# A change to a kernel

A Trainium2 kernel in Tile for eight cores. Each change is traced through the code before it is run; then its result is given, and at the end why.

## The inputs

From the reference program:

~~~python
D_MODEL = 1024
BATCH = 1
SEQ = 256
DEPTH = 1
HEAD_DIM = 64
N_GROUPS = 4
GROUP_WIDTH = D_MODEL // N_GROUPS
H_FOX = GROUP_WIDTH // HEAD_DIM
H_DIFF = GROUP_WIDTH // HEAD_DIM
DIFF_QK_DIM = HEAD_DIM // 2
H_DSA = GROUP_WIDTH // HEAD_DIM
H_IDX = 4
D_IDX = 64
K_SEL_MAX = 256
CONV_CH = GROUP_WIDTH
CONV_WIDTH = 31
Q_BLOCK = 128
NUM_BUCKETS = 32
MAX_DISTANCE = 128
N_BIAS_HEADS = H_DIFF + H_DSA
N_EXPERTS = 32
TOP_K = 4
D_FF = D_MODEL
SWIGLU_LIMIT = 7.0
SWIGLU_ALPHA = 1.702
FORGET_BIAS_INIT = 4.0
DEEPNORM_ALPHA = (2 * DEPTH) ** 0.25
DEEPNORM_BETA = (8 * DEPTH) ** -0.25
LN_EPS = 1e-5
IN_WIDTHS = (GROUP_WIDTH, GROUP_WIDTH, GROUP_WIDTH, H_FOX,
             GROUP_WIDTH, GROUP_WIDTH, GROUP_WIDTH,
             GROUP_WIDTH, GROUP_WIDTH, GROUP_WIDTH, H_IDX * D_IDX, D_IDX, H_IDX,
             2 * CONV_CH)
N_IN = sum(IN_WIDTHS)
SPLIT_POINTS = tuple(sum(IN_WIDTHS[:i + 1]) for i in range(len(IN_WIDTHS) - 1))
V_SLOTS = (2, 6, 9)
F_SLOT = 3
~~~

The reference program's inputs, by name, type and shape, before any split over the cores:

~~~text
x: bfloat16 [1, 256, 1024]
rel_bias: bfloat16 [32, 8]
w_in: bfloat16 [1, 1024, 3144]
forget_b: bfloat16 [1, 4]
diff_lambda: bfloat16 [1, 4, 32]
diff_norm_g: bfloat16 [1, 64]
conv_w: bfloat16 [1, 31, 256]
conv_b: bfloat16 [1, 256]
conv_ln_g: bfloat16 [1, 256]
conv_ln_b: bfloat16 [1, 256]
w_out: bfloat16 [1, 1024, 1024]
ln1_g: bfloat16 [1, 1024]
ln1_b: bfloat16 [1, 1024]
router_w: bfloat16 [1, 1024, 32]
router_b: bfloat16 [1, 32]
w_gu: bfloat16 [1, 32, 1024, 2048]
b_gu: bfloat16 [1, 32, 2048]
w_down: bfloat16 [1, 32, 1024, 1024]
b_down: bfloat16 [1, 32, 1024]
ln2_g: bfloat16 [1, 1024]
ln2_b: bfloat16 [1, 1024]
~~~

## The kernel

This version passes the check below. Parts that the changes do not touch are left out, as marked.

~~~python
import math
import ml_dtypes
import numpy as np
import concourse.bass as bass
import concourse.tile as tile
from concourse import mybir
BF = mybir.dt.bfloat16
F32 = mybir.dt.float32
ALU = mybir.AluOpType
ACT = mybir.ActivationFunctionType
AX = mybir.AxisListType
GROUPS = [list(range(8))]
ALPHA = 2.0 ** 0.25
EPS = 1e-5
NEG = -1e30
NBF = ml_dtypes.bfloat16
FQ, FK, FV, FF = 0, 256, 512, 768
DQ, DK, DV = 772, 1028, 1284
SQ, SK, SV = 1540, 1796, 2052
IQ, IK, IW = 2308, 2564, 2628
CU = 2632
def input_shard_spec():
    c8 = ("core_a", "core_b", "hbm")
    return {
        "forget_b": (None, ("core_a", "core_b")),
        "conv_w": (None, None, c8),
        "conv_b": (None, c8),
        "w_out": (None, None, c8),
        "w_gu": (None, "core_a", None, ("core_b", "hbm")),
        "b_gu": (None, "core_a", ("core_b", "hbm")),
        "w_down": (None, "core_a", ("core_b", "hbm"), None),
        "b_down": (None, "core_a", None),
    }
def _bucket(dist):
    n = np.maximum(dist, 0)
    nf = np.maximum(n, 1).astype(np.float32)
    large = 16 + (np.log(nf / np.float32(16)) / np.float32(math.log(8.0)) * np.float32(16)).astype(np.int32)
    return np.where(n < 16, n, np.minimum(large, 31))
def _tables():
    ident = np.eye(128, dtype=np.float32)
    oh = np.zeros((2, 32, 512), np.float32)
    mask = np.zeros((2, 128, 256), np.float32)
    for b in range(2):
        j = np.arange(384)
        d = 128 * b + 127 - j
        bk = _bucket(d)
        ok = d >= 0
        oh[b, bk[ok], j[ok]] = 1.0
        oh[b, 0, j[~ok]] = 1.0
        mask[b] = NEG * (np.arange(256)[None, :] > 128 * b + 127 - np.arange(128)[:, None])
    rs = np.zeros((128, 2, 32), np.float32)
    for p in range(128):
        for w in range(2):
            rs[p, w, 16 * w + p % 16] = 1.0
    i4 = np.zeros((128, 32), np.float32)
    for p in range(128):
        i4[p, p % 32] = 1.0
    return ident, oh, mask, rs, i4
def kernel(tc: tile.TileContext, ins: dict, outs: list) -> None:
    nc = tc.nc
    out = outs[0]
    ident_np, oh_np, mask_np, rs_np, i4_np = _tables()
    consts = np.concatenate([ident_np, ident_np[:, ::-1], i4_np, rs_np.reshape(128, 64)], axis=1)
    t_const = nc.inline_tensor(consts.astype(NBF), name="t_const")
    t_oh = nc.inline_tensor(oh_np.astype(NBF), name="t_oh")
    t_mask = nc.inline_tensor(mask_np.astype(NBF), name="t_mask")
    bias_dram = nc.dram_tensor("bias_rows", [2, 512], BF)
    pid = nc.partition_id()
    h = pid // 2
    blk = pid % 2
    grp = pid // 4
    nc.scalar.preload_act_table_set("natural_log_exp_and_others")
    def rsqrt(o, i, bias):
        nc.scalar.activation(out=o, in_=i, func=ACT.Ln, bias=bias)
        nc.scalar.activation(out=o, in_=o, func=ACT.Exp, scale=-0.5)
    with tc.sbuf_pool(name="const", bufs=1) as cp, tc.sbuf_pool(name="wts", bufs=9) as wp:
        with tc.sbuf_pool(name="front", bufs=1) as fp:
            xs = fp.tile([128, 2, 1024], BF, name="xs")
            xv = ins["x"][0].rearrange("(u p) d -> p u d", p=128)
            nc.sync.dma_start(out=xs[:, 0, :], in_=xv[:, 0, :])
            ct = cp.tile([128, 352], BF, name="ct")
            nc.scalar.dma_start(out=ct[:], in_=t_const[:, :])
            ident, flip, i4 = ct[:, 0:128], ct[:, 128:256], ct[:, 256:288]
            rst = ct[:, 288:352].rearrange("p (w c) -> p w c", w=2)
            nc.sync.dma_start(out=xs[:, 1, :], in_=xv[:, 1, :])
            w_in = ins["w_in"][0].rearrange("(k p) c -> p k c", p=128)
            wi = fp.tile([128, 8, 324], BF, name="wi")
            nc.sync.dma_start(out=wi[:], in_=w_in[:, :, IQ:IQ + 324])
            oh = fp.tile([32, 512], BF, name="oh")
            nc.scalar.dma_start(out=oh[:], in_=t_oh[bass.ds(blk, 1), :, :].rearrange("o r c -> (o r) c"))
            rel = fp.tile([32, 2], BF, name="rel")
            nc.gpsimd.dma_start(out=rel[:].unsqueeze(2), in_=ins["rel_bias"].rearrange("b (t h) -> b t h", t=2)[:, :, bass.ds(h, 1)])
            mask = fp.tile([128, 256], BF, name="mask")
            nc.scalar.dma_start(out=mask[:], in_=t_mask[bass.ds(blk, 1), :, :].rearrange("o r c -> (o r) c"))
            wc = fp.tile([128, 8, 64], BF, name="wc")
            nc.sync.dma_start(out=wc[:, :, 0:32], in_=w_in[:, :, bass.ds(CU + pid * 32, 32)])
            nc.sync.dma_start(out=wc[:, :, 32:64], in_=w_in[:, :, bass.ds(CU + 256 + pid * 32, 32)])
            wh = fp.tile([128, 8, 9, 64], BF, name="wh")
            slots = [(8, DK), (7, DQ), (2, FK), (3, SK), (0, FQ), (1, SQ), (4, FV), (5, SV), (6, DV)]
            for n, (i, base) in enumerate(slots):
                nc.sync.dma_start(out=wh[:, :, i, :], in_=w_in[:, :, bass.ds(base + h * 64, 64)])
            cwr = fp.tile([32, 32], BF, name="cwr")
            nc.vector.memset(cwr[:], 0.0)
            nc.gpsimd.dma_start(out=cwr[0:31, :], in_=ins["conv_w"][0])
            wf = fp.tile([128, 8, 1], BF, name="wf")
            nc.gpsimd.dma_start(out=wf[:], in_=w_in[:, :, bass.ds(FF + h, 1)])
            cb = fp.tile([128, 32], BF, name="cb")
            nc.gpsimd.dma_start(out=cb[:], in_=ins["conv_b"][0:1, :].to_broadcast([128, 32]))
            fb = fp.tile([128, 1], BF, name="fb")
            nc.gpsimd.dma_start(out=fb[:], in_=ins["forget_b"][0:1, 0:1].to_broadcast([128, 1]))
            wo = fp.tile([64, 12, 128], BF, name="wo")
            nc.sync.dma_start(out=wo[:], in_=ins["w_out"][0][0:768, :].rearrange("(s p) c -> p s c", p=64))
            woc = fp.tile([128, 2, 128], BF, name="woc")
            nc.sync.dma_start(out=woc[:], in_=ins["w_out"][0][768:1024, :].rearrange("(s p) c -> p s c", p=128))
            wg_t, wd_t, pieces = [], [], []
            for e in range(16):
                a = wp.tile([128, 8, 512], BF, name="wg")
                d = wp.tile([128, 2, 1024], BF, name="wd")
                wg_t.append(a)
                wd_t.append(d)
            issued = []
            def sync_dep(i, on):
                tc.add_manual_dep(i.ins, on.ins.name, mybir.DependencyInfo(mybir.DependencyClass.Sync, mybir.DependencyReason.DATA), reason="weights queue")
            def load_weights(n, after=None):
                for _ in range(n):
                    j = len(issued)
                    e, part = j // 3, j % 3
                    if part < 2:
                        src = ins["w_gu"][0, e].rearrange("(k p) c -> p k c", p=128)[:, 4 * part:4 * part + 4, :]
                        dm = nc.sync.dma_start(out=wg_t[e][:, 4 * part:4 * part + 4, :], in_=src)
                    else:
                        dm = nc.sync.dma_start(out=wd_t[e][:], in_=ins["w_down"][0, e].rearrange("(k p) c -> p k c", p=128))
                    if j >= 3:
                        sync_dep(dm, issued[j - 3])
                    if after is not None:
                        sync_dep(dm, after)
                        after = None
                    issued.append(dm)
            load_weights(13)
            ut = fp.tile([128, 2, 256], F32, name="ut")
            nc.gpsimd.memset(ut[:], 1.0)
            nc.gpsimd.affine_select(out=ut[:], in_=ut[:], pattern=[[-128, 2], [1, 256]], compare_op=ALU.is_ge, fill=0.0, base=0, channel_multiplier=-1)
            ones = cp.tile([128, 128], BF, name="ones")
            nc.vector.memset(ones[:], 1.0)
            eps = cp.tile([128, 1], F32, name="eps")
            nc.vector.memset(eps[:], EPS)
            epsd = cp.tile([128, 1], F32, name="epsd")
            nc.vector.memset(epsd[:], 64 * EPS)
            onesf = cp.tile([128, 128], F32, name="onesf")
            nc.vector.memset(onesf[:], 1.0)
            ia = cp.tile([128, 2, 128], BF, name="ia")
            ah = float(np.float32(ALPHA / 8).astype(NBF))
            nc.vector.tensor_scalar(out=ia[:, 0, :], in0=ident, scalar1=ah, scalar2=None, op0=ALU.mult)
            nc.vector.tensor_scalar(out=ia[:, 1, :], in0=ident, scalar1=ALPHA / 8 - ah, scalar2=None, op0=ALU.mult)
            x1T = cp.tile([128, 8, 256], BF, name="x1T")
            with tc.psum_pool(name="pf", bufs=1) as pf:
                def ps(tag, shape, dt=F32, bufs=None):
                    return pf.tile(shape, dt, tag=tag, name=tag, bufs=bufs or 1)
                bps = ps("sm", [2, 512], bufs=2)
                nc.tensor.matmul(bps[:], rel[:], oh[:], start=True, stop=True)
                brow = fp.tile([2, 512], BF, name="brow")
                nc.vector.tensor_copy(out=brow[:], in_=bps[:])
                nc.gpsimd.dma_start(out=bias_dram[:, :], in_=brow[:])
                bias = []
                for i in range(2):
                    t = fp.tile([128, 256], BF, name=f"bias{i}")
                    nc.gpsimd.dma_start(out=t[:], in_=bass.AP(bias_dram, i * 512, [[1, 128], [1, 256]]))
                    bias.append(t)
                bias.append(mask)
                dl = fp.tile([128, 4, 32], BF, name="dl")
                nc.gpsimd.dma_start(out=dl[:], in_=ins["diff_lambda"][0:1, :, :].to_broadcast([128, 4, 32]))
                prow = fp.tile([32, 128], BF, name="prow")
# ... lines 173 to 175 left out
                lp2 = fp.tile([128, 2, 32], F32, name="lp2")
                nc.vector.tensor_tensor(out=lp2[:], in0=dl[:, 0::2, :], in1=dl[:, 1::2, :], op=ALU.mult)
                ls = fp.tile([128, 2], F32, name="ls")
                nc.vector.tensor_reduce(out=ls[:], in_=lp2[:], axis=AX.X, op=ALU.add)
                nc.scalar.activation(out=ls[:], in_=ls[:], func=ACT.Exp)
                nlam = fp.tile([128, 1], F32, name="nlam")
                nc.vector.scalar_tensor_tensor(out=nlam[:], in0=ls[:, 1:2], scalar=-0.2, in1=ls[:, 0:1], op0=ALU.add, op1=ALU.subtract)
                xT = fp.tile([128, 8, 256], BF, name="xT")
# ... lines 184 to 190 left out
                xq = fp.tile([128, 8, 128], BF, name="xq")
                nc.vector.tensor_copy(out=xq[:, :, ::-1], in_=xT[:, :, bass.ds(blk * 128, 128)])
                def proj(w, mov, m, n, tag="pj", bufs=2):
                    p = ps(tag, [m, n], bufs=bufs)
                    for k in range(8):
                        nc.tensor.matmul(p[:], w(k), mov(k), start=k == 0, stop=k == 7)
                    return p
                whf = wh[:].rearrange("p k s c -> p k (s c)")
                iqT = fp.tile([128, 2, 128], BF, name="iqT")
# ... lines 200 to 202 left out
                ikT = fp.tile([128, 256], BF, name="ikT")
# ... lines 204 to 208 left out
                iw = fp.tile([128, 4], F32, name="iw")
# ... lines 210 to 212 left out
                rel_s = fp.tile([128, 4, 256], F32, name="rel_s")
# ... lines 214 to 218 left out
                sco = fp.tile([128, 256], F32, name="sco")
# ... lines 220 to 222 left out
                m8 = fp.tile([128, 8], F32, name="m8")
# ... lines 224 to 226 left out
                sel = fp.tile([128, 256], BF, name="sel")
                nc.vector.tensor_scalar(out=sel[:], in0=sco[:], scalar1=-2.9e38, scalar2=NEG, op0=ALU.is_gt, op1=ALU.mult)
                p = proj(lambda k: wc[:, k, :], lambda k: xT[:, k, :], 64, 256)
                th = fp.tile([32, 256], F32, name="th")
                nc.vector.tensor_scalar(out=th[:], in0=p[32:64, :], scalar1=-40.0, scalar2=None, op0=ALU.max)
                nc.scalar.activation(out=th[:], in_=th[:], func=ACT.Exp, scale=-1.0)
                h4 = fp.tile([128, 28 + 256 + 4], BF, name="h4")
# ... lines 234 to 239 left out
                cl = fp.tile([128, 8, 32], BF, name="cl")
                cwp = ps("sm", [32, 32], BF, bufs=2)
                nc.tensor.transpose(cwp[:], cwr[:], ident[0:32, 0:32])
                cwt = fp.tile([128, 8], BF, name="cwt")
# ... lines 244 to 250 left out
                cps = ps("sm", [128, 2, 32], bufs=2)
# ... lines 252 to 255 left out
                cmine = fp.tile([128, 2, 32], BF, name="cmine")
                nc.vector.tensor_tensor(out=cmine[:], in0=cps[:], in1=cb[:].unsqueeze(1).to_broadcast([128, 2, 32]), op=ALU.add)
                call = fp.tile([128, 2, 256], BF, name="call")
# ... lines 259 to 261 left out
                rw = cp.tile([128, 8, 32], BF, name="rw")
                rwv = ins["router_w"][0].rearrange("(k p) e -> p k e", p=128)
                nc.gpsimd.dma_start(out=rw[:, :, 0:16], in_=rwv[:, :, bass.ds(grp * 16, 16)])
                nc.gpsimd.dma_start(out=rw[:, :, 16:32], in_=rwv[:, :, bass.ds(16 - grp * 16, 16)])
                rb = cp.tile([1, 32], BF, name="rb")
                nc.gpsimd.dma_start(out=rb[:, 0:16], in_=ins["router_b"][:, bass.ds(grp * 16, 16)])
                nc.gpsimd.dma_start(out=rb[:, 16:32], in_=ins["router_b"][:, bass.ds(16 - grp * 16, 16)])
                bgu = cp.tile([16, 512], BF, name="bgu")
                nc.gpsimd.dma_start(out=bgu[:], in_=ins["b_gu"][0])
                bdn = cp.tile([16, 1024], BF, name="bdn")
                nc.gpsimd.dma_start(out=bdn[:], in_=ins["b_down"][0])
                l2g = cp.tile([32, 1024], BF, name="l2g")
                l2b = cp.tile([32, 1024], BF, name="l2b")
                nc.gpsimd.dma_start(out=l2g[:], in_=ins["ln2_g"][0:1, :].to_broadcast([32, 1024]))
                nc.gpsimd.dma_start(out=l2b[:], in_=ins["ln2_b"][0:1, :].to_broadcast([32, 1024]))
                kT = fp.tile([128, 256], BF, name="kT")
                p = proj(lambda k: whf[:, k, 128:256], lambda k: xT[:, k, :], 128, 256)
                nc.scalar.copy(out=kT[:], in_=p[:])
                qT = fp.tile([128, 128], BF, name="qT")
                p = proj(lambda k: whf[:, k, 0:128], lambda k: xq[:, k, :], 128, 128)
                nc.scalar.activation(out=qT[:], in_=p[:], func=ACT.Copy, scale=0.125)
                dkT = fp.tile([64, 256], BF, name="dkT")
                p = proj(lambda k: wh[:, k, 8, :], lambda k: xT[:, k, :], 64, 256)
                nc.scalar.copy(out=dkT[:], in_=p[:])
                dqT = fp.tile([64, 128], BF, name="dqT")
                p = proj(lambda k: wh[:, k, 7, :], lambda k: xq[:, k, :], 64, 128)
                nc.scalar.activation(out=dqT[:], in_=p[:], func=ACT.Copy, scale=32 ** -0.5)
                v = fp.tile([128, 2, 3, 64], BF, name="v")
                ff = fp.tile([128, 2], F32, name="ff")
# ... lines 291 to 298 left out
                ab = fp.tile([128, 2], F32, name="ab")
# ... lines 300 to 302 left out
                sp = fp.tile([128, 2], F32, name="sp")
                nc.vector.tensor_scalar(out=sp[:], in0=ff[:], scalar1=-1.0, scalar2=0.0, op0=ALU.mult, op1=ALU.max)
                nc.vector.tensor_tensor(out=sp[:], in0=sp[:], in1=ab[:], op=ALU.add)
                spb = fp.tile([128, 2, 128], F32, name="spb")
                for u in range(2):
                    nc.vector.tensor_scalar(out=spb[:, u, :], in0=onesf[:], scalar1=sp[:, u:u + 1], scalar2=None, op0=ALU.mult)
                pp = ps("sm", [128, 32], BF, bufs=2)
                nc.tensor.transpose(pp[:], prow[:], ident[0:32, 0:32])
                prm = cp.tile([128, 32], F32, name="prm")
                nc.scalar.copy(out=prm[:], in_=pp[:])
                send = fp.tile([64, 3, 128], BF, name="send")
                def softmax_rows(s_ap, pname):
                    nm = fp.tile([128, 1], F32, name=pname + "m")
                    nc.vector.tensor_reduce(out=nm[:], in_=s_ap, axis=AX.X, op=ALU.max, negate=True)
                    pr = fp.tile([128, 256], BF, name=pname + "p")
                    sm = fp.tile([128, 1], F32, name=pname + "s")
                    nc.scalar.activation(out=pr[:], in_=s_ap, func=ACT.Exp, bias=nm[:], accum_out=sm[:])
                    rc = fp.tile([128, 1], F32, name=pname + "r")
                    nc.vector.reciprocal(out=rc[:], in_=sm[:])
                    return pr, rc
                def pv(pn, vi, name):
                    tp = ps("sm", [128, 2, 128], BF, bufs=2)
                    for u in range(2):
                        nc.tensor.transpose(tp[:, u, :], pn[:, u * 128:(u + 1) * 128], flip)
                    pT = fp.tile([128, 2, 128], BF, name=name + "T")
                    nc.scalar.copy(out=pT[:], in_=tp[:])
                    y = ps("pj", [64, 128], bufs=2)
                    for u in range(2):
                        nc.tensor.matmul(y[:], v[:, u, vi, :], pT[:, u, :], start=u == 0, stop=u == 1)
                    return y
                s = ps("sc", [128, 256], bufs=2)
# ... lines 334 to 343 left out
                    s = ps("sc", [128, 256], bufs=2)
# ... lines 345 to 351 left out
                pd = fp.tile([128, 256], BF, name="pd")
                nc.vector.scalar_tensor_tensor(out=pd[:], in0=p0[:], scalar=r0[:], in1=p1[:], op0=ALU.mult, op1=ALU.add)
                y = pv(pd, 2, "df")
                yd = fp.tile([64, 128], F32, name="yd")
                nc.scalar.copy(out=yd[:], in_=y[:])
                ysq = fp.tile([64, 128], BF, name="ysq")
# ... lines 358 to 360 left out
                rms = fp.tile([64, 128], F32, name="rms")
                rsqrt(rms[:], msq[:], epsd[0:64, :])
                dngf = fp.tile([64, 1], F32, name="dngf")
                nc.vector.tensor_scalar(out=dngf[:], in0=prm[0:64, 20:21], scalar1=6.4, scalar2=None, op0=ALU.mult)
                nc.vector.scalar_tensor_tensor(out=send[:, 1, :], in0=yd[:], scalar=dngf[:], in1=rms[:], op0=ALU.mult, op1=ALU.mult)
                s = ps("sc", [128, 256], bufs=2)
# ... lines 367 to 374 left out
                yall = fp.tile([64, 8, 3, 128], BF, name="yall")
# ... lines 376 to 378 left out
                xn = fp.tile([128, 2, 256], BF, name="xn")
                for u in range(2):
                    st = fp.tile([128, 6], F32, name=f"cst{u}")
                    nc.vector.bn_stats(out=st[:], in_=call[:, u, :])
                    mv = fp.tile([128, 2], F32, name=f"cmv{u}")
# ... lines 384 to 386 left out
                yc = fp.tile([128, 2, 256], BF, name="yc")
                for c in range(2):
                    tp = ps("sm", [128, 2, 128], BF, bufs=2)
                    for u in range(2):
                        nc.tensor.transpose(tp[:, u, :], xn[:, u, c * 128:(c + 1) * 128], ident)
                    lin = fp.tile([128, 256], F32, name=f"lin{c}")
                    nc.vector.tensor_scalar(out=lin[:], in0=tp[:].rearrange("p u c -> p (u c)"), scalar1=prm[:, 16 + c:17 + c], scalar2=prm[:, 18 + c:19 + c], op0=ALU.mult, op1=ALU.add)
                    tn = fp.tile([128, 256], F32, name=f"tn{c}")
# ... lines 395 to 399 left out
                load_weights(3, ysent)
                zp = ps("pj", [128, 2, 128], bufs=2)
                for u in range(2):
                    for c in range(2):
                        nc.tensor.matmul(zp[:, u, :], yc[:, c, u * 128:(u + 1) * 128], woc[:, c, :], start=c == 0, stop=False)
                    for n in range(12):
                        kind, hh = n // 4, n % 4
                        nc.tensor.matmul(zp[:, u, :], yall[:, 2 * hh + u, kind, :], wo[:, kind * 4 + hh, :], start=False, stop=n == 11)
                z = fp.tile([128, 2, 128], F32, name="z")
                zd = nc.vector.scalar_tensor_tensor(out=z[:], in0=xs[:, :, bass.ds(pid * 128, 128)], scalar=ALPHA, in1=zp[:], op0=ALU.mult, op1=ALU.add)
                zall = fp.tile([128, 2, 8, 128], F32, name="zall")
                with tc.collective(replica_groups=GROUPS, shared_outs=[zall[:]], sems=1) as cc:
                    cc.remote_dma_broadcast_einops(zall[:], z[:], remote_sem=cc.sems[0], repeat="R p u f -> S p u R f")
                    cc.wait_inc(cc.sems[0], 16, acquire=[zall[:]])
                load_weights(48 - len(issued), zd)
                xh = cp.tile([128, 2, 1024], BF, name="xh")
                for u in range(2):
                    st = fp.tile([128, 2, 6], F32, name=f"zst{u}")
                    for c in range(2):
                        nc.vector.bn_stats(out=st[:, c, :], in_=zall[:, u, 4 * c:4 * c + 4, :].rearrange("p r f -> p (r f)"))
                    mv = fp.tile([128, 2], F32, name=f"zmv{u}")
                    nc.vector.bn_aggr(out=mv[:], in_=st[:])
                    rsqrt(mv[:, 1:2], mv[:, 1:2], eps[:])
                    nc.vector.tensor_scalar(out=xh[:, u, :], in0=zall[:, u, :, :].rearrange("p r f -> p (r f)"), scalar1=mv[:, 0:1], scalar2=mv[:, 1:2], op0=ALU.subtract, op1=ALU.mult)
                for k in range(0, 8, 2):
                    tp = ps("big", [128, 2, 2, 128], BF, bufs=2)
                    for kk in range(2):
                        for u in range(2):
                            nc.tensor.transpose(tp[:, kk, u, :], xh[:, u, (k + kk) * 128:(k + kk + 1) * 128], ident)
                    for kk in range(2):
                        i, o = tp[:, kk, :, :].rearrange("p u c -> p (u c)"), x1T[:, k + kk, :]
                        if kk == 0:
                            nc.vector.tensor_scalar(out=o, in0=i, scalar1=prm[:, k:k + 1], scalar2=prm[:, 8 + k:9 + k], op0=ALU.mult, op1=ALU.add)
                        else:
                            nc.scalar.activation(out=o, in_=i, func=ACT.Identity, scale=prm[:, k + 1:k + 2], bias=prm[:, 9 + k:10 + k])
                gates = cp.tile([128, 2, 32], F32, name="gates")
                lgs = fp.tile([128, 2, 36], F32, name="lgs")
                nc.vector.memset(lgs[:], 3e38)
                for w in range(2):
                    lg = ps("sm", [128, 32], bufs=2)
                    for k in range(8):
                        nc.tensor.matmul(lg[:], x1T[:, k, w * 128:(w + 1) * 128], rw[:, k, :], start=k == 0, stop=False)
                    nc.tensor.matmul(lg[:], ones[0:1, :], rb[:], start=False, stop=True)
                    nc.vector.tensor_copy(out=lgs[:, w, 0:32], in_=lg[:])
                    t8 = fp.tile([128, 8], F32, name=f"t8{w}")
                    nc.vector.max(out=t8[:], in_=lgs[:, w, 0:32])
                    nv = fp.tile([128, 1], F32, name=f"nv{w}")
                    nc.vector.tensor_scalar(out=nv[:], in0=t8[:, 0:1], scalar1=-1.0, scalar2=None, op0=ALU.mult)
                    nc.vector.memset(t8[:, 4:8], 3e38)
                    mk = fp.tile([128, 36], F32, name=f"mk{w}")
                    nc.vector.match_replace(out=mk[:], in_to_replace=t8[:], in_values=lgs[:, w, :], imm_value=-3e38)
                    ex = fp.tile([128, 32], F32, name=f"ex{w}")
                    nc.scalar.activation(out=ex[:], in_=lgs[:, w, 0:32], func=ACT.Exp, bias=nv[:])
                    gs = fp.tile([128, 1], F32, name=f"gs{w}")
                    nc.vector.scalar_tensor_tensor(out=ex[:], in0=mk[:, 0:32], scalar=-2.9e38, in1=ex[:], op0=ALU.is_lt, op1=ALU.mult, accum_out=gs[:])
                    nc.vector.reciprocal(out=gs[:], in_=gs[:])
                    nc.vector.tensor_scalar(out=gates[:, w, :], in0=ex[:], scalar1=gs[:], scalar2=None, op0=ALU.mult)
        with tc.psum_pool(name="pm", bufs=1) as pm, tc.sbuf_pool(name="moe", bufs=3) as mp, tc.sbuf_pool(name="late", bufs=1) as lp:
            acc = pm.tile([128, 2, 1024], F32, name="acc")
            gT = cp.tile([16, 2, 128], BF, name="gT")
            g16 = cp.tile([128, 2, 16], BF, name="g16")
            nc.vector.tensor_copy(out=g16[:], in_=gates[:, :, 0:16])
            gtp = pm.tile([16, 2, 128], BF, tag="hT", name="gtp", bufs=2)
            for w in range(2):
                nc.tensor.transpose(gtp[:, w, :], g16[:, w, :], ident)
            nc.vector.tensor_scalar(out=gT[:], in0=gtp[:], scalar1=0.25, scalar2=None, op0=ALU.mult)
            gh = cp.tile([128, 2, 16], F32, name="gh")
            nc.vector.tensor_scalar(out=gh[:], in0=gates[:, :, 0:16], scalar1=0.5, scalar2=None, op0=ALU.mult)
            for w in range(2):
                for c in range(2):
                    nc.tensor.matmul(acc[:, w, c * 512:(c + 1) * 512], gT[:, w, :], bdn[:, c * 512:(c + 1) * 512], start=True, stop=False)
                for k in range(8):
                    for t in range(2):
                        nc.tensor.matmul(acc[:, w, k * 128:(k + 1) * 128], x1T[:, k, w * 128:(w + 1) * 128], ia[:, t, :], start=False, stop=False, skip_group_check=True)
            for e in range(16):
                for w in range(2):
                    gu = pm.tile([128, 512], F32, tag="gu", name="gu", bufs=2)
                    nc.tensor.matmul(gu[:], ident[0:16, e:e + 1].to_broadcast([16, 128]), bgu[:], start=True, stop=False)
                    for k in range(8):
                        nc.tensor.matmul(gu[:], x1T[:, k, w * 128:(w + 1) * 128], wg_t[e][:, k, :], start=False, stop=k == 7)
                    guv = gu[:].rearrange("p (f t) -> p f t", t=2)
                    g = mp.tile([128, 256], F32, name="g")
                    nc.vector.tensor_scalar(out=g[:], in0=guv[:, :, 0], scalar1=7.0, scalar2=None, op0=ALU.min)
                    th = mp.tile([128, 256], F32, name="th")
                    nc.scalar.activation(out=th[:], in_=g[:], func=ACT.Tanh, scale=0.851)
                    up = mp.tile([128, 256], F32, name="up")
                    nc.vector.tensor_scalar(out=up[:], in0=guv[:, :, 1], scalar1=7.0, scalar2=-7.0, op0=ALU.min, op1=ALU.max)
                    nc.vector.scalar_tensor_tensor(out=up[:], in0=up[:], scalar=1.0, in1=g[:], op0=ALU.add, op1=ALU.mult)
                    nc.vector.tensor_scalar(out=th[:], in0=th[:], scalar1=1.0, scalar2=gh[:, w, e:e + 1], op0=ALU.add, op1=ALU.mult)
                    hh = mp.tile([128, 256], BF, name="hh")
                    nc.vector.tensor_tensor(out=hh[:], in0=up[:], in1=th[:], op=ALU.mult)
                    tp = pm.tile([128, 2, 128], BF, tag="hT", name="tp", bufs=2)
                    for f in range(2):
                        nc.tensor.transpose(tp[:, f, :], hh[:, f * 128:(f + 1) * 128], ident)
                    hT = mp.tile([128, 2, 128], BF, name="hT")
                    nc.scalar.copy(out=hT[:], in_=tp[:])
                    for c in range(2):
                        for f in range(2):
                            nc.tensor.matmul(acc[:, w, c * 512:(c + 1) * 512], hT[:, f, :], wd_t[e][:, f, c * 512:(c + 1) * 512],
                                             start=False, stop=(e == 15 and f == 1))
            part = lp.tile([128, 2, 1024], BF, name="part")
            nc.vector.tensor_copy(out=part[:, 0, :], in_=acc[:, 0, :])
            nc.scalar.copy(out=part[:, 1, :], in_=acc[:, 1, :])
            got = lp.tile([128, 2, 1024], BF, name="got")
            with tc.collective(replica_groups=GROUPS, shared_outs=[got[:]], sems=1) as cc:
                cc.remote_dma_broadcast_einops(got[:], part[:], remote_sem=cc.sems[0], rearrange="R (S a) w f -> S (R a) w f")
                cc.wait_inc(cc.sems[0], 16, acquire=[got[:]])
            zf = [pm.tile([32, 512], F32, tag="gu", name="zf", bufs=2) for _ in range(2)]
            for c in range(2):
                for w in range(2):
                    nc.tensor.matmul(zf[c][:], rst[:, w, :], got[:, w, c * 512:(c + 1) * 512], start=w == 0, stop=w == 1)
            st = lp.tile([32, 2, 6], F32, name="fst")
            for c in range(2):
                nc.vector.bn_stats(out=st[:, c, :], in_=zf[c][:])
            mv = lp.tile([32, 2], F32, name="fmv")
            nc.vector.bn_aggr(out=mv[:], in_=st[:])
            rsqrt(mv[:, 1:2], mv[:, 1:2], eps[0:32, :])
            zn = lp.tile([32, 1024], F32, name="zn")
            for c in range(2):
                nc.vector.tensor_scalar(out=zn[:, c * 512:(c + 1) * 512], in0=zf[c][:], scalar1=mv[:, 0:1], scalar2=mv[:, 1:2], op0=ALU.subtract, op1=ALU.mult)
            nc.vector.tensor_tensor(out=zn[:], in0=zn[:], in1=l2g[:], op=ALU.mult)
            fin = lp.tile([32, 1024], BF, name="fin")
            nc.vector.tensor_tensor(out=fin[:], in0=zn[:], in1=l2b[:], op=ALU.add)
            fall = lp.tile([32, 8, 1024], BF, name="fall")
            with tc.collective(replica_groups=GROUPS, shared_outs=[fall[:]], sems=1) as cc:
                cc.remote_dma_broadcast_einops(fall[:], fin[:], remote_sem=cc.sems[0], repeat="R p f -> S p R f")
                cc.wait_inc(cc.sems[0], 16, acquire=[fall[:]])
# ... lines 527 to 530 left out
~~~

## The check

Each version is built for the chip and then run in the instruction-level simulator with its race detector on. The run must end, and the outputs must be finite and agree with the reference within bounds. A version can fail by a data race, a semaphore race, a deadlock, NaN or inf, wrong values, a read of memory that it has not written, or a refusal by the build. The simulator fills memory that was never written with NaN and refuses most reads of bytes that still belong to an earlier tile. Tile gives a tile its slot at its first write; tiles of one tag take their slots in the order in which the code first writes them, while other ready work may be reordered; a deadlock over slots is found when the kernel is built.

## Change 1, to the kernel above

~~~diff
--- before.py
+++ after.py
@@ -13,6 +13,7 @@
 ALPHA = 2.0 ** 0.25
 EPS = 1e-5
 NEG = -1e30
+CAP = 64
 NBF = ml_dtypes.bfloat16
 FQ, FK, FV, FF = 0, 256, 512, 768
 DQ, DK, DV = 772, 1028, 1284
@@ -60,9 +61,17 @@
     nc = tc.nc
     out = outs[0]
     ident_np, oh_np, mask_np, rs_np, i4_np = _tables()
-    consts = np.concatenate([ident_np, ident_np[:, ::-1], i4_np, rs_np.reshape(128, 64)], axis=1)
+    tri = (np.arange(128)[:, None] < np.arange(128)[None, :]).astype(np.float32)
+    slot = np.broadcast_to(np.arange(CAP) - 128.0, (128, CAP))
+    consts = np.concatenate([ident_np, ident_np[:, ::-1], i4_np, rs_np.reshape(128, 64), tri, slot], axis=1)
     t_const = nc.inline_tensor(consts.astype(NBF), name="t_const")
     t_oh = nc.inline_tensor(oh_np.astype(NBF), name="t_oh")
+    own_np = np.zeros((8, 128, 2, 32), np.float32)
+    for r in range(8):
+        for a in range(16):
+            for u in range(2):
+                own_np[r, 16 * r + a, u, 16 * u + a] = 1.0
+    t_own = nc.inline_tensor(own_np.reshape(8, 128, 64).astype(NBF), name="t_own")
     t_mask = nc.inline_tensor(mask_np.astype(NBF), name="t_mask")
     bias_dram = nc.dram_tensor("bias_rows", [2, 512], BF)
     pid = nc.partition_id()
@@ -78,10 +87,11 @@
             xs = fp.tile([128, 2, 1024], BF, name="xs")
             xv = ins["x"][0].rearrange("(u p) d -> p u d", p=128)
             nc.sync.dma_start(out=xs[:, 0, :], in_=xv[:, 0, :])
-            ct = cp.tile([128, 352], BF, name="ct")
+            ct = cp.tile([128, 480 + CAP], BF, name="ct")
             nc.scalar.dma_start(out=ct[:], in_=t_const[:, :])
             ident, flip, i4 = ct[:, 0:128], ct[:, 128:256], ct[:, 256:288]
             rst = ct[:, 288:352].rearrange("p (w c) -> p w c", w=2)
+            tri, slot = ct[:, 352:480], ct[:, 480:480 + CAP]
             nc.sync.dma_start(out=xs[:, 1, :], in_=xv[:, 1, :])
             w_in = ins["w_in"][0].rearrange("(k p) c -> p k c", p=128)
             wi = fp.tile([128, 8, 324], BF, name="wi")
@@ -148,10 +158,6 @@
             nc.vector.memset(epsd[:], 64 * EPS)
             onesf = cp.tile([128, 128], F32, name="onesf")
             nc.vector.memset(onesf[:], 1.0)
-            ia = cp.tile([128, 2, 128], BF, name="ia")
-            ah = float(np.float32(ALPHA / 8).astype(NBF))
-            nc.vector.tensor_scalar(out=ia[:, 0, :], in0=ident, scalar1=ah, scalar2=None, op0=ALU.mult)
-            nc.vector.tensor_scalar(out=ia[:, 1, :], in0=ident, scalar1=ALPHA / 8 - ah, scalar2=None, op0=ALU.mult)
             x1T = cp.tile([128, 8, 256], BF, name="x1T")
             with tc.psum_pool(name="pf", bufs=1) as pf:
                 def ps(tag, shape, dt=F32, bufs=None):
@@ -272,6 +278,14 @@
                 nc.gpsimd.dma_start(out=bdn[:], in_=ins["b_down"][0])
                 l2g = cp.tile([32, 1024], BF, name="l2g")
                 l2b = cp.tile([32, 1024], BF, name="l2b")
+                ownb = fp.tile([128, 64], BF, name="ownb")
+                nc.gpsimd.dma_start(out=ownb[:], in_=t_own[bass.ds(pid, 1), :, :].rearrange("o r c -> (o r) c"))
+                own = fp.tile([128, 2, 32], F32, name="own")
+                nc.gpsimd.tensor_copy(out=own[:].rearrange("p u c -> p (u c)"), in_=ownb[:])
+                r1g = cp.tile([32, 1024], BF, name="r1g")
+                r1b = cp.tile([32, 1024], BF, name="r1b")
+                nc.gpsimd.dma_start(out=r1g[:], in_=ins["ln1_g"][0:1, :].to_broadcast([32, 1024]))
+                nc.gpsimd.dma_start(out=r1b[:], in_=ins["ln1_b"][0:1, :].to_broadcast([32, 1024]))
                 nc.gpsimd.dma_start(out=l2g[:], in_=ins["ln2_g"][0:1, :].to_broadcast([32, 1024]))
                 nc.gpsimd.dma_start(out=l2b[:], in_=ins["ln2_b"][0:1, :].to_broadcast([32, 1024]))
                 kT = fp.tile([128, 256], BF, name="kT")
@@ -412,6 +426,12 @@
                     cc.remote_dma_broadcast_einops(zall[:], z[:], remote_sem=cc.sems[0], repeat="R p u f -> S p u R f")
                     cc.wait_inc(cc.sems[0], 16, acquire=[zall[:]])
                 load_weights(48 - len(issued), zd)
+                zres = cp.tile([32, 1024], F32, name="zres")
+                for c in range(2):
+                    zo = ps("sc", [32, 512], bufs=2)
+                    for u in range(2):
+                        nc.tensor.matmul(zo[:], own[:, u, :], zall[:, u, 4 * c:4 * c + 4, :].rearrange("p r f -> p (r f)"), start=u == 0, stop=u == 1)
+                    nc.scalar.copy(out=zres[:, c * 512:(c + 1) * 512], in_=zo[:])
                 xh = cp.tile([128, 2, 1024], BF, name="xh")
                 for u in range(2):
                     st = fp.tile([128, 2, 6], F32, name=f"zst{u}")
@@ -433,6 +453,7 @@
                         else:
                             nc.scalar.activation(out=o, in_=i, func=ACT.Identity, scale=prm[:, k + 1:k + 2], bias=prm[:, 9 + k:10 + k])
                 gates = cp.tile([128, 2, 32], F32, name="gates")
+                msk = fp.tile([128, 2, 16], BF, name="msk")
                 lgs = fp.tile([128, 2, 36], F32, name="lgs")
                 nc.vector.memset(lgs[:], 3e38)
                 for w in range(2):
@@ -454,6 +475,21 @@
                     nc.vector.scalar_tensor_tensor(out=ex[:], in0=mk[:, 0:32], scalar=-2.9e38, in1=ex[:], op0=ALU.is_lt, op1=ALU.mult, accum_out=gs[:])
                     nc.vector.reciprocal(out=gs[:], in_=gs[:])
                     nc.vector.tensor_scalar(out=gates[:, w, :], in0=ex[:], scalar1=gs[:], scalar2=None, op0=ALU.mult)
+                    nc.vector.tensor_scalar(out=msk[:, w, :], in0=mk[:, 0:16], scalar1=-2.9e38, scalar2=None, op0=ALU.is_lt)
+                pps = ps("sm", [128, 3, 16], bufs=2)
+                nc.tensor.matmul(pps[:, 0, :], tri, msk[:, 0, :], start=True, stop=True)
+                nc.tensor.matmul(pps[:, 1, :], ones[:], msk[:, 0, :], start=True, stop=False)
+                nc.tensor.matmul(pps[:, 1, :], tri, msk[:, 1, :], start=False, stop=True)
+                nc.tensor.matmul(pps[:, 2, :], ones[:], msk[:, 0, :], start=True, stop=False)
+                nc.tensor.matmul(pps[:, 2, :], ones[:], msk[:, 1, :], start=False, stop=True)
+                posm = cp.tile([128, 2, 16], BF, name="posm")
+                nc.vector.scalar_tensor_tensor(out=posm[:], in0=pps[:, 0:2, :], scalar=-128.0, in1=msk[:], op0=ALU.add, op1=ALU.mult)
+                cnt = cp.tile([1, 16], mybir.dt.int32, name="cnt")
+                nc.vector.tensor_copy(out=cnt[:], in_=pps[0:1, 2, :])
+                gh = cp.tile([128, 2, 16], F32, name="gh")
+                nc.vector.tensor_scalar(out=gh[:], in0=gates[:, :, 0:16], scalar1=0.5, scalar2=None, op0=ALU.mult)
+                gov = cp.tile([128, 2, 16], F32, name="gov")
+                nc.vector.scalar_tensor_tensor(out=gov[:], in0=pps[:, 0:2, :], scalar=float(CAP), in1=gh[:], op0=ALU.is_ge, op1=ALU.mult)
         with tc.psum_pool(name="pm", bufs=1) as pm, tc.sbuf_pool(name="moe", bufs=3) as mp, tc.sbuf_pool(name="late", bufs=1) as lp:
             acc = pm.tile([128, 2, 1024], F32, name="acc")
             gT = cp.tile([16, 2, 128], BF, name="gT")
@@ -463,40 +499,117 @@
             for w in range(2):
                 nc.tensor.transpose(gtp[:, w, :], g16[:, w, :], ident)
             nc.vector.tensor_scalar(out=gT[:], in0=gtp[:], scalar1=0.25, scalar2=None, op0=ALU.mult)
-            gh = cp.tile([128, 2, 16], F32, name="gh")
-            nc.vector.tensor_scalar(out=gh[:], in0=gates[:, :, 0:16], scalar1=0.5, scalar2=None, op0=ALU.mult)
             for w in range(2):
                 for c in range(2):
                     nc.tensor.matmul(acc[:, w, c * 512:(c + 1) * 512], gT[:, w, :], bdn[:, c * 512:(c + 1) * 512], start=True, stop=False)
-                for k in range(8):
-                    for t in range(2):
-                        nc.tensor.matmul(acc[:, w, k * 128:(k + 1) * 128], x1T[:, k, w * 128:(w + 1) * 128], ia[:, t, :], start=False, stop=False, skip_group_check=True)
-            for e in range(16):
-                for w in range(2):
-                    gu = pm.tile([128, 512], F32, tag="gu", name="gu", bufs=2)
-                    nc.tensor.matmul(gu[:], ident[0:16, e:e + 1].to_broadcast([16, 128]), bgu[:], start=True, stop=False)
-                    for k in range(8):
-                        nc.tensor.matmul(gu[:], x1T[:, k, w * 128:(w + 1) * 128], wg_t[e][:, k, :], start=False, stop=k == 7)
-                    guv = gu[:].rearrange("p (f t) -> p f t", t=2)
-                    g = mp.tile([128, 256], F32, name="g")
-                    nc.vector.tensor_scalar(out=g[:], in0=guv[:, :, 0], scalar1=7.0, scalar2=None, op0=ALU.min)
-                    th = mp.tile([128, 256], F32, name="th")
-                    nc.scalar.activation(out=th[:], in_=g[:], func=ACT.Tanh, scale=0.851)
-                    up = mp.tile([128, 256], F32, name="up")
-                    nc.vector.tensor_scalar(out=up[:], in0=guv[:, :, 1], scalar1=7.0, scalar2=-7.0, op0=ALU.min, op1=ALU.max)
-                    nc.vector.scalar_tensor_tensor(out=up[:], in0=up[:], scalar=1.0, in1=g[:], op0=ALU.add, op1=ALU.mult)
-                    nc.vector.tensor_scalar(out=th[:], in0=th[:], scalar1=1.0, scalar2=gh[:, w, e:e + 1], op0=ALU.add, op1=ALU.mult)
-                    hh = mp.tile([128, 256], BF, name="hh")
-                    nc.vector.tensor_tensor(out=hh[:], in0=up[:], in1=th[:], op=ALU.mult)
-                    tp = pm.tile([128, 2, 128], BF, tag="hT", name="tp", bufs=2)
+            S = lp.tile([128, 2, 16, CAP], BF, name="S")
+            SG = lp.tile([128, 2, 16, CAP], BF, name="SG")
+            xg_t = {}
+            def gather(q):
+                es = slice(4 * q, 4 * q + 4)
+                for u in range(2):
+                    nc.vector.tensor_tensor(out=S[:, u, es, :], in0=posm[:, u, es].unsqueeze(2).to_broadcast([128, 4, CAP]),
+                                            in1=slot.unsqueeze(1).to_broadcast([128, 4, CAP]), op=ALU.is_equal)
+                    nc.gpsimd.tensor_tensor(out=SG[:, u, es, :], in0=S[:, u, es, :], in1=gh[:, u, es].unsqueeze(2).to_broadcast([128, 4, CAP]), op=ALU.mult)
+                xg = mp.tile([128, 8, 4, CAP], BF, name="xg")
+                for k in range(0, 8, 2):
+                    gp = pm.tile([128, 2, 4 * CAP], F32, tag="g", name="gp", bufs=2)
+                    for kk in range(2):
+                        for u in range(2):
+                            nc.tensor.matmul(gp[:, kk, :], xh[:, u, (k + kk) * 128:(k + kk + 1) * 128], S[:, u, es, :].rearrange("p e c -> p (e c)"), start=u == 0, stop=u == 1)
+                    for kk in range(2):
+                        i, o = gp[:, kk, :], xg[:, k + kk, :, :].rearrange("p e c -> p (e c)")
+                        if kk == 0:
+                            nc.vector.tensor_scalar(out=o, in0=i, scalar1=prm[:, k:k + 1], scalar2=prm[:, 8 + k:9 + k], op0=ALU.mult, op1=ALU.add)
+                        else:
+                            nc.scalar.activation(out=o, in_=i, func=ACT.Identity, scale=prm[:, k + 1:k + 2], bias=prm[:, 9 + k:10 + k])
+                xg_t[q] = xg
+            def swiglu(gate, up_in, o, shape, gain=None):
+                g = mp.tile(shape, F32, name="g")
+                nc.vector.tensor_scalar(out=g[:], in0=gate, scalar1=7.0, scalar2=None, op0=ALU.min)
+                th = mp.tile(shape, F32, name="th")
+                nc.scalar.activation(out=th[:], in_=g[:], func=ACT.Tanh, scale=0.851)
+                up = mp.tile(shape, F32, name="up")
+                nc.vector.tensor_scalar(out=up[:], in0=up_in, scalar1=7.0, scalar2=-7.0, op0=ALU.min, op1=ALU.max)
+                nc.vector.scalar_tensor_tensor(out=up[:], in0=up[:], scalar=1.0, in1=g[:], op0=ALU.add, op1=ALU.mult)
+                if gain is None:
+                    nc.vector.scalar_tensor_tensor(out=o, in0=th[:], scalar=1.0, in1=up[:], op0=ALU.add, op1=ALU.mult)
+                else:
+                    nc.vector.tensor_scalar(out=th[:], in0=th[:], scalar1=1.0, scalar2=gain, op0=ALU.add, op1=ALU.mult)
+                    nc.vector.tensor_tensor(out=o, in0=up[:], in1=th[:], op=ALU.mult)
+            h_t = {}
+            def first(j):
+                gu = pm.tile([128, 2, 4, CAP], F32, tag="gu", name="gu", bufs=2)
+                for i in range(2):
+                    e = 2 * j + i
+                    for q in range(4):
+                        t, mt = q // 2, q % 2
+                        cols = slice(256 * mt + t, 256 * mt + 256, 2)
+                        nc.tensor.matmul(gu[:, i, q, :], bgu[:, cols], ident[0:16, e:e + 1].to_broadcast([16, CAP]), start=True, stop=False)
+                        for k in range(8):
+                            nc.tensor.matmul(gu[:, i, q, :], wg_t[e][:, k, cols], xg_t[e // 4][:, k, e % 4, :], start=False, stop=k == 7)
+                hb = mp.tile([128, 2, 2, CAP], BF, name="hb")
+                swiglu(gu[:, :, 0:2, :], gu[:, :, 2:4, :], hb[:], [128, 2, 2, CAP])
+                h_t[j] = hb
+            def second(j, last):
+                gps = pm.tile([128, 2, 128], BF, tag="g", name="gps", bufs=2)
+                for u in range(2):
+                    nc.tensor.transpose(gps[:, u, :], SG[:, u, 2 * j:2 * j + 2, :].rearrange("p e c -> p (e c)"), ident)
+                G = mp.tile([128, 2, 128], BF, name="G")
+                nc.scalar.copy(out=G[:], in_=gps[:])
+                ysb = mp.tile([128, 1024], BF, name="ysb")
+                for c in range(2):
+                    yp = pm.tile([128, 512], F32, tag="g", name="yp", bufs=2)
                     for f in range(2):
-                        nc.tensor.transpose(tp[:, f, :], hh[:, f * 128:(f + 1) * 128], ident)
-                    hT = mp.tile([128, 2, 128], BF, name="hT")
-                    nc.scalar.copy(out=hT[:], in_=tp[:])
-                    for c in range(2):
+                        for i in range(2):
+                            nc.tensor.matmul(yp[64 * i:64 * i + 64, :], h_t[j][:, i, f, :], wd_t[2 * j + i][:, f, c * 512:(c + 1) * 512], start=f == 0, stop=f == 1)
+                    (nc.scalar.copy, nc.vector.tensor_copy)[c](out=ysb[:, c * 512:(c + 1) * 512], in_=yp[:])
+                for c in range(2):
+                    for u in range(2):
+                        nc.tensor.matmul(acc[:, u, c * 512:(c + 1) * 512], G[:, u, :], ysb[:, c * 512:(c + 1) * 512], start=False, stop=last)
+            def overflow(e):
+                n = nc.values_load(cnt[0:1, e:e + 1], min_val=0, max_val=256)
+                with tc.If(n > CAP):
+                    for w in range(2):
+                        gu = pm.tile([128, 512], F32, tag="gu", name="gu", bufs=2)
+                        nc.tensor.matmul(gu[:], ident[0:16, e:e + 1].to_broadcast([16, 128]), bgu[:], start=True, stop=False)
+                        for k in range(8):
+                            nc.tensor.matmul(gu[:], x1T[:, k, w * 128:(w + 1) * 128], wg_t[e][:, k, :], start=False, stop=k == 7)
+                        guv = gu[:].rearrange("p (f t) -> p f t", t=2)
+                        hh = mp.tile([128, 256], BF, name="hh")
+                        swiglu(guv[:, :, 0], guv[:, :, 1], hh[:], [128, 256], gov[:, w, e:e + 1])
+                        tp = pm.tile([128, 2, 128], BF, tag="g", name="tp", bufs=2)
                         for f in range(2):
-                            nc.tensor.matmul(acc[:, w, c * 512:(c + 1) * 512], hT[:, f, :], wd_t[e][:, f, c * 512:(c + 1) * 512],
-                                             start=False, stop=(e == 15 and f == 1))
+                            nc.tensor.transpose(tp[:, f, :], hh[:, f * 128:(f + 1) * 128], ident)
+                        hT = mp.tile([128, 2, 128], BF, name="hT")
+                        nc.scalar.copy(out=hT[:], in_=tp[:])
+                        for c in range(2):
+                            for f in range(2):
+                                nc.tensor.matmul(acc[:, w, c * 512:(c + 1) * 512], hT[:, f, :], wd_t[e][:, f, c * 512:(c + 1) * 512], start=False, stop=False)
+            rst_ = lp.tile([32, 2, 6], F32, name="rst_")
+            for c in range(2):
+                nc.vector.bn_stats(out=rst_[:, c, :], in_=zres[:, c * 512:(c + 1) * 512])
+            rmv = lp.tile([32, 2], F32, name="rmv")
+            nc.vector.bn_aggr(out=rmv[:], in_=rst_[:])
+            rsqrt(rmv[:, 1:2], rmv[:, 1:2], eps[0:32, :])
+            nc.scalar.preload_act_table_set("exp_and_others")
+            nc.vector.tensor_scalar(out=zres[:], in0=zres[:], scalar1=rmv[:, 0:1], scalar2=rmv[:, 1:2], op0=ALU.subtract, op1=ALU.mult)
+            nc.gpsimd.tensor_tensor(out=zres[:], in0=zres[:], in1=r1g[:], op=ALU.mult)
+            nc.gpsimd.tensor_tensor(out=zres[:], in0=zres[:], in1=r1b[:], op=ALU.add)
+            res = lp.tile([32, 2, 1024], BF, name="res")
+            nc.gpsimd.tensor_scalar(out=res[:, 0, :], in0=zres[:], scalar1=ALPHA, scalar2=None, op0=ALU.mult)
+            nc.vector.scalar_tensor_tensor(out=res[:, 1, :], in0=zres[:], scalar=ALPHA, in1=res[:, 0, :], op0=ALU.mult, op1=ALU.subtract)
+            gather(0)
+            first(0)
+            for j in range(8):
+                if j % 2 == 0 and j < 6:
+                    gather(j // 2 + 1)
+                if j < 7:
+                    first(j + 1)
+                for i in range(2):
+                    overflow(2 * j + i)
+                second(j, j == 7)
+            nc.scalar.preload_act_table_set("natural_log_exp_and_others")
             part = lp.tile([128, 2, 1024], BF, name="part")
             nc.vector.tensor_copy(out=part[:, 0, :], in_=acc[:, 0, :])
             nc.scalar.copy(out=part[:, 1, :], in_=acc[:, 1, :])
@@ -506,8 +619,10 @@
                 cc.wait_inc(cc.sems[0], 16, acquire=[got[:]])
             zf = [pm.tile([32, 512], F32, tag="gu", name="zf", bufs=2) for _ in range(2)]
             for c in range(2):
+                for t in range(2):
+                    nc.tensor.matmul(zf[c][:], ident[0:32, 0:32], res[:, t, c * 512:(c + 1) * 512], start=t == 0, stop=False)
                 for w in range(2):
-                    nc.tensor.matmul(zf[c][:], rst[:, w, :], got[:, w, c * 512:(c + 1) * 512], start=w == 0, stop=w == 1)
+                    nc.tensor.matmul(zf[c][:], rst[:, w, :], got[:, w, c * 512:(c + 1) * 512], start=False, stop=w == 1)
             st = lp.tile([32, 2, 6], F32, name="fst")
             for c in range(2):
                 nc.vector.bn_stats(out=st[:, c, :], in_=zf[c][:])
~~~

### Trace

1. Hunks in order.
 - `CAP = 64` is added. The host constants gain `tri` and `slot`, and `t_own` is a new inline tensor.
 - `ct` widens from 352 to 544 columns, with two new views.
 - `ia` is removed.
 - `ownb`, `r1g` and `r1b` are loaded on the gpsimd queue, and `own` is copied from `ownb` by `nc.gpsimd.tensor_copy`.
 - `zres` is filled through PSUM tag `sc`, and `msk` is added in the router loop.
 - `pps` (tag `sm`), `posm`, `cnt`, `gh` and `gov` are added, and `gh` moves up from the expert section.
 - The expert loop becomes `gather`, `first`, `second` and `overflow`. The PSUM tags there are `g` and `gu`, and the new SBUF tiles are `S`, `SG`, `xg`, `hb`, `G`, `ysb`, `rst_`, `rmv` and `res`.
 - Two table preloads are added, and `zf` gains two matmuls per half.

2. Constants. The concatenated width is 128+128+32+64+128+64 = 544, and `480 + CAP` = 544. `tri` is at 352:480 and `slot` at 480:544, so both views fall inside the DMA write. `slot` holds -128 to -65, exact in bf16. `own` is written by `nc.gpsimd.tensor_copy` from `ownb`, both in SBUF, so GpSimd is legal there.

3. `zres`. `zo` is [32, 512] fp32, or 2048 bytes, one bank of tag `sc`. `own[:, u, :]` is [128, 32] F32 and `zall` is F32, acquired by the `wait_inc` above. For rank r, row 16u+a selects token 128u+16r+a. The final `rearrange="R (S a) w f -> S (R a) w f"` sends rows 16S+a for both w, and `rst` maps w to rows 16w+a. The row orders agree.

4. `pps`. One tile of 48 fp32 lies in one bank. Does the third `start=True` destroy a group? The order is plane 0 closed, plane 1 start then stop, plane 2 start then stop. The Trainium skill's PSUM page says `first_mm` clears bits and not data, and no earlier group is still open at a clear. `posm` is (position - 128)*mask. A selected position 0 gives -128 and matches slot 0; an unselected token gives 0 and matches no slot. A position of 64 gives -64, beyond -65. Positions over 127 reach at most 127, are exact in bf16, and match nothing. `gov` compares the position with 64 and multiplies by `gh`, whose unselected entries are zero.

5. `gather(q)`. For q=0, `es` is 0:4; for q=3 it is 12:16. `gp` is [128, 2, 256] fp32, one bank, and the two kk groups run one after the other. The SG operation on GpSimd reads only SBUF. `xg` q is made before its use: at j=0 gather(1), at j=2 gather(2), at j=4 gather(3), while `first(2)` (experts 4 and 5) is called at j=1. That order is sound.

6. `first(j)`. `gu` is 2*4*64 = 512 fp32, one bank. For q=3, t=1 and mt=1, `cols` is 257 to 511 by 2, which is 128 columns. Eight groups are opened and closed in turn. `hb` has shape [128, 2, 2, 64], matching `gu[:, :, 0:2, :]`.

7. `second(j)`. The `yp` halves start at partitions 0 and 64. With f outer, both groups are open in one bank, but in different quadrants, which the skill's PSUM page calls independent. `G[:, u, :]` has 128 rows, ordered i then slot, as does `ysb`. The accumulation into `acc` follows the bias matmul with `start=True` for each bank.

8. PSUM space in pool `pm`. Before the change, `acc` [128, 2, 1024] F32 is 8192 bytes, 4 banks; tag `hT` with `bufs=2` takes 2 banks and tag `gu` with `bufs=2` takes 2, in all 8. After the change, does the `hT` tag disappear? The expert-loop `tp` moves to `tag="g"`, but `gtp = pm.tile([16, 2, 128], BF, tag="hT", name="gtp", bufs=2)` lies between two hunks. Old line 459 is `gT` and the next hunk begins at old 463 with `for w in range(2)`, so old 460 to 462 are `g16`, its copy and `gtp`, unchanged. The new line numbers (495, then 499) leave the same three lines. The `hT` tag stays.

9. The sum is then `acc` 4 banks, `hT` 2, `gu` 2 and `g` 2, a total of 10. Each slot is padded to one bank, even for `gtp` with 512 bytes. The Trainium skill's PSUM page gives 8 banks of 2 KiB per partition. A tag owns its slots for the whole pool, so `g` does not fall into the slots of `hT`. The pool asks for 20 KiB where 16 KiB exist. This suspicion stays open as a failure.

10. SBUF space in the late phase, in bytes per partition.
 - `wts`: 9*(8192+4096) = 110592.
 - `cp`: ct 1088, ones 256, eps and epsd 64, onesf 512, x1T 4096, rw 512, rb 64, bgu 1024, bdn 2048, l2g and l2b 4096, r1g and r1b 4096, prm 128, zres 4096, xh 4096, gates 256, posm 64, cnt 64, gh 128, gov 128, gT 512, g16 64; together 27392.
 - `mp`: (xg 4096, g, th and up 3072, hb 512, G 512, ysb 2048, hh 512, hT 512) = 11264, times 3 = 33792.
 - `lp`: S, SG, res, part, got and zn 24576, fin 2048, fall 16384, small tiles 192; together 43200.
 
 The total is 214976. The skill's SBUF page gives about 208 KiB usable, 212992. The sum is roughly 2 KB over, though that limit is stated as approximate. This is a second, less certain space fault of the same class.

11. Remaining places. `overflow` reads `cnt`, written from `pps[0:1, 2, :]`, and `n > CAP` guards work whose tiles are first written and last read inside the block. The preload pair brackets Tanh and returns to the set used by the final `rsqrt`. `zf` now opens its group with `res` and closes with `rst` at w=1. None of these yields a fault.

12. Weighing. The arithmetic of the compacted expert path holds in the printed code. The PSUM pool demands 10 banks of 8, which does not depend on any schedule and arises before anything runs. The SBUF total adds a weaker reason of the same kind. The forecast is a refusal at the build for lack of space.

Verdict before the run: the build refuses it (chance of passing: 5 in 100).

### Result

The version was refused by the build.

~~~text
ValueError: Not enough space for pool "front" with 77.40625 kb per partition, max_allocated=0 in MemoryType.SB. There was 73.09375 kb per partition left
Pool allocated at kernel.py:105
~~~

## Trying a fix

Pool `front` asks for 77.40625 kb where 73.09375 kb is left: 4416 bytes too many. `wts` holds 110592 bytes and step 10's `const` sum is 27392. The change grows `const` by 8320 bytes net, mainly `zres`, `r1g` and `r1b`, and `front` by 448 through `own`, `ownb` and `msk`. The message implies 212832 bytes in all, so step 10's later 214976 also fails, by 2144. Step 9's PSUM sum fails too, 10 banks against 8, because `gtp` keeps tag `hT` alive. A repair must free 4416 bytes in the front phase and 2144 in the expert phase. One `wts` buffer pair fewer frees 12288 in both, with every new tile kept; `gtp` moves to tag `g`, where the other expert-phase transposes already are.

~~~diff
--- before.py
+++ after.py
@@ -83,5 +83,5 @@
         nc.scalar.activation(out=o, in_=i, func=ACT.Ln, bias=bias)
         nc.scalar.activation(out=o, in_=o, func=ACT.Exp, scale=-0.5)
-    with tc.sbuf_pool(name="const", bufs=1) as cp, tc.sbuf_pool(name="wts", bufs=9) as wp:
+    with tc.sbuf_pool(name="const", bufs=1) as cp, tc.sbuf_pool(name="wts", bufs=8) as wp:
         with tc.sbuf_pool(name="front", bufs=1) as fp:
             xs = fp.tile([128, 2, 1024], BF, name="xs")
@@ -496,5 +496,5 @@
             g16 = cp.tile([128, 2, 16], BF, name="g16")
             nc.vector.tensor_copy(out=g16[:], in_=gates[:, :, 0:16])
-            gtp = pm.tile([16, 2, 128], BF, tag="hT", name="gtp", bufs=2)
+            gtp = pm.tile([16, 2, 128], BF, tag="g", name="gtp", bufs=2)
             for w in range(2):
                 nc.tensor.transpose(gtp[:, w, :], g16[:, w, :], ident)
~~~

`front` then has 85.09375 kb for 77.40625, the expert phase sums to 202688 bytes, and PSUM to 4+2+2 banks. Expert 8 now waits for `second(0)`, which needs only experts 0 and 1 and runs after `first(1)` with 2 and 3, so no wait should close a cycle. Risks are faults the space error hid: the conditional with its loaded count, the interleaved `yp` groups, and allocations in left-out lines. They leave a pass more likely than not. Chance of passing: 66 in 100.

The patched version passed the check.

The run confirms that the patched build fits and that the conditional, its loaded count and the `yp` groups pass the check; it was not run on a chip. The run does not show whether any count exceeded 64, so it does not show that the work inside `tc.If(n > CAP)` was executed. The patch cures the space fault. It gives up one expert of prefetch: expert 8's `wg` loads now wait for `overflow(0)` and its `wd` load for `second(0)`. The `gtp` line was not tested alone, so the run does not prove the 10-bank refusal. No other printed place needs mending.

## Why change 1 failed

The deciding rule is that a pool must fit beside every pool open around it. The message shows it: `front` opens inside `const` and `wts`, and those two count in full, including `const` tiles such as `zres` and `posm` that are written only later. The Trainium skill's SBUF page gives about 208 KiB usable, an approximate bound; the message fixes the exact one.

Together `const` and `front` grow by 8768 bytes. The passing kernel had 4352 bytes of slack in this phase, which protected it before the change.

The PSUM excess has its own rule, 8 banks per partition, and the refusal came before that pool was reached. Before the change `hT`, `gu` and `acc` filled exactly 8 banks, so a new tag with banks of its own fits only if as many banks are freed, for example by dropping a tag or by giving one fewer buffers.

On a chip. The build refuses this version, so no program exists and nothing reaches a chip.

The trace in hindsight. The forecast of a refusal for lack of space was right, but its first cause was not the one reported: the verdict rested on step 9's PSUM sum, while the message names `front`, a pool the trace never summed.

Step 12 is wrong in ranking the 10 banks first. Step 10's sum of 214976 recounts correctly, but it covers only the late phase. The same `const` and `wts` figures in it would have shown `front` too little room.

Step 9's 10 banks and step 10's excess stand as two further faults by count; neither was run alone. The patched version has neither: `gtp` shares tag `g`, and the late sum is 202688.

To carry over. When a change adds tiles to a long-lived pool, sum SBUF in every phase in which that pool is open, the earlier nested pools first, and count PSUM banks per tag, including tags kept alive by unchanged lines between hunks.
